# A change to a kernel

A Trainium2 kernel in raw Bass. Each change is traced through the code before it is run; then its result is given, and at the end why.

## The inputs

From the reference program:

~~~python
D_MODEL = 1024
BATCH = 1
SEQ = 1024
DEPTH = 2
DEC_BATCH = 1
DEC_SEQ = 32
PAST_LEN = 1024
CHUNK = 64
QBLOCK = 128
D_MIX = D_MODEL
M_HEADS = 8
M_DK = 64
M_DV = 64
M_WIDTH = M_HEADS * M_DV
A_HEADS = 8
NOPE_DIM = 64
ROPE_DIM = 32
V_DIM = 64
A_WIDTH = A_HEADS * V_DIM
Q_RANK = 256
KV_RANK = 256
ROPE_THETA = 10000.0
D_FF = -(-8 * D_MODEL // (3 * 256)) * 256
RMS_EPS = 1e-6
F_BIAS_INIT = 3.0
ATTN_SCALE = (NOPE_DIM + ROPE_DIM) ** -0.5
IN_SIZES = (M_HEADS * M_DK, M_HEADS * M_DK, M_WIDTH, M_WIDTH, 2 * M_HEADS, Q_RANK, KV_RANK, ROPE_DIM)
D_IN = 2 * M_HEADS * M_DK + 2 * M_WIDTH + 2 * M_HEADS + Q_RANK + KV_RANK + ROPE_DIM
kernel_name = "hymba_mlstm_mla_streaming_step"
_drawn_inputs = setup_inputs
def setup_inputs(seed: int = 0) -> dict:
    key = jax.random.key(seed)
    ks = jax.random.split(key, 24)
    f32 = jnp.float32
    def nrm(k, shape, scale):
        return jax.random.normal(k, shape, f32) * scale
    def gain(k, shape):
        return 1.0 + 0.05 * jax.random.normal(k, shape, f32)
    b_gates = jnp.concatenate([nrm(ks[8], (DEPTH, M_HEADS), 0.1),
                               F_BIAS_INIT + nrm(ks[9], (DEPTH, M_HEADS), 0.5)], axis=-1)
    return {
        "x_prompt": nrm(ks[0], (BATCH, SEQ, D_MODEL), 1.0),
        "x_sample": nrm(ks[1], (DEC_BATCH, DEC_SEQ, D_MODEL), 1.0),
        "cache_ckv": nrm(ks[2], (DEPTH, DEC_BATCH, PAST_LEN, KV_RANK), 1.0),
        "cache_krope": nrm(ks[3], (DEPTH, DEC_BATCH, PAST_LEN, ROPE_DIM), 1.0),
        "state_mlstm_C": nrm(ks[4], (DEPTH, DEC_BATCH, M_HEADS, M_DK, M_DV), 0.5),
        "state_mlstm_n": nrm(ks[5], (DEPTH, DEC_BATCH, M_HEADS, M_DK), 0.5),
        "state_mlstm_m": nrm(ks[6], (DEPTH, DEC_BATCH, M_HEADS), 1.0),
        "g_pre_mix": gain(ks[10], (DEPTH, D_MODEL)),
        "g_post_mix": gain(ks[11], (DEPTH, D_MODEL)),
        "g_pre_ffn": gain(ks[12], (DEPTH, D_MODEL)),
        "g_post_ffn": gain(ks[13], (DEPTH, D_MODEL)),
        "w_in": nrm(ks[7], (DEPTH, D_MODEL, D_IN), D_MODEL ** -0.5),
        "b_gates": b_gates,
        "g_mlstm_head": gain(ks[14], (DEPTH, M_WIDTH)),
        "g_q_norm": gain(ks[15], (DEPTH, Q_RANK)),
        "w_uq": nrm(ks[16], (DEPTH, Q_RANK, A_HEADS * (NOPE_DIM + ROPE_DIM)), Q_RANK ** -0.5),
        "g_kv_norm": gain(ks[17], (DEPTH, KV_RANK)),
        "w_ukv": nrm(ks[18], (DEPTH, KV_RANK, A_HEADS * (NOPE_DIM + V_DIM)), KV_RANK ** -0.5),
        "w_out": nrm(ks[19], (DEPTH, D_MIX, D_MODEL), D_MIX ** -0.5),
        "w_ffn_in": nrm(ks[20], (DEPTH, D_MODEL, 2 * D_FF), D_MODEL ** -0.5),
        "w_ffn_out": nrm(ks[21], (DEPTH, D_FF, D_MODEL), D_FF ** -0.5),
    }
def setup_inputs(seed=0):
    import zlib
    import numpy as np
    out = dict(_drawn_inputs(seed))
    spreads = {}
    factors = {'g_q_norm': 4.183}
    for name, (base, spread) in spreads.items():
        noise = np.random.default_rng([zlib.crc32(name.encode()), seed]).standard_normal(out[name].shape)
        drawn = base * np.exp(spread * noise) if base else spread * noise
        out[name] = jnp.asarray(drawn.astype(out[name].dtype))
    for name, factor in factors.items():
        out[name] = (out[name] * factor).astype(out[name].dtype)
    return out
~~~

## The kernel

This version passes the check below. Parts that the changes do not touch are left out, as marked.

~~~python
from contextlib import ExitStack
import concourse.bass as bass
from concourse import mybir
F32 = mybir.dt.float32
F32R = mybir.dt.float32r
ALU = mybir.AluOpType
ACT = mybir.ActivationFunctionType
AX = mybir.AxisListType.X
P = 128
D = 1024
KT = D // P
SEQ, DEC, PAST = 1024, 32, 1024
T = SEQ + DEC
# ... lines 14 to 16 left out
HEADS, HD = 8, 64
PAIRS = HEADS // 2
# ... lines 19 to 24 left out
TP = CH * P
CG = 3
KEYS = T + PAST
HB = HD + 1
# ... lines 29 to 31 left out
SCALE = float(96) ** -0.5
NEG = -1e30
COL_Q, COL_K, COL_V, COL_O, COL_G = 0, 512, 1024, 1536, 2048
# ... lines 35 to 53 stand in the diff
MAX_BLOCKS = [(_i, _k, min(_k + BANK, (_i + 1) * P)) for _i in range(SEQ // P) for _k in range(0, (_i + 1) * P, BANK)]
NM = len(MAX_BLOCKS)
def encoder_step(nc, a, o):
    with ExitStack() as ctx:
# ... lines 58 to 61 left out
        def home(name, col, cols, dt=F32, rows=P):
            return nc.alloc_sbuf_tensor_at(name, [rows, cols], dt, offset=base + 4 * col)
# ... lines 64 to 68 left out
        def sem(name):
            return ctx.enter_context(nc.semaphore(name))
        X = sb("residual", KT * T)
        Y = sb("branch", KT * T)
        STAGE = place[0]
        HH, HL = sb("act_hi", KT * T, F32R), sb("act_lo", KT * T, F32R)
# ... lines 75 to 83 left out
        UROW = sb("b_minus_m", TP, rows=8)
        TRIG = home("trig", UCOL, T)[64:128, :]
        IDN = sb("identity", P)
# ... lines 87 to 100 left out
        PS = ctx.enter_context(nc.psum_tensor("acc", [P, 8 * BANK], F32))
        x_spill = nc.dram_tensor("x_spill", [P, KT * T], F32, kind="Internal").ap()
        def bank(b, w, rows=(0, P), off=0):
            return PS[rows[0]:rows[1], b * BANK + off:b * BANK + off + w]
        def pset(s, rows=(0, P)):
            return PS[rows[0]:rows[1], 3 * s * BANK:3 * (s + 1) * BANK].rearrange("p (n c) -> p n c", n=3)[:, :, 0:TG]
        def by(ap, n):
            return ap.rearrange("p (n c) -> p n c", n=n)
# ... lines 109 to 114 left out
        def yt(k):
            return Y[:, k * T:(k + 1) * T]
        QT, KTT, VT, OM = X[:, 0:TP], X[:, TP:2 * TP], X[:, 2 * TP:3 * TP], X[:, 3 * TP:3 * TP + T]
# ... lines 118 to 121 left out
        def cs(c, rows=(0, P), cols=(0, 2 * HB)):
# ... lines 123 to 126 left out
        QTS = (QT, Y[:, 4 * T:4 * T + TP])
        KTS = (KTT, Y[:, 4 * T + TP:4 * T + 2 * TP])
# ... lines 129 to 136 left out
        CQH, CQL = home("cq_hi", STAGE, 2 * T, F32R), home("cq_lo", STAGE + 2 * T, 2 * T, F32R)
        CKH, CKL = home("ckv_hi", STAGE + 4 * T, 2 * T, F32R), home("ckv_lo", STAGE + 6 * T, 2 * T, F32R)
        HEAD0, HEAD1 = STAGE + 8 * T, STAGE + 8 * T + 4 * SEQ
        QH = [home(f"q_hi{i}", c, SEQ, F32R) for i, c in enumerate((HEAD0, HEAD1))]
        QL = [home(f"q_lo{i}", c + SEQ, SEQ, F32R) for i, c in enumerate((HEAD0, HEAD1))]
        KH = [home(f"k_hi{i}", c + 2 * SEQ, SEQ, F32R) for i, c in enumerate((HEAD0, HEAD1))]
        KL = [home(f"k_lo{i}", c + 3 * SEQ, SEQ, F32R) for i, c in enumerate((HEAD0, HEAD1))]
        NAT, QA = home("latent_rows", HEAD1, CH * 288), home("sample_absorbed", HEAD1 + CH * 288, 512)
        OCH, OCL = home("sample_latent_hi", HEAD1 + CH * 288, 512, F32R), home("sample_latent_lo", HEAD1 + CH * 288 + 512, 512, F32R)
        CKN = home("cache_krope_rows", HEAD1 + 4 * SEQ, 256)
# ... lines 147 to 154 stand in the diff
        KRF = Y[64:96, 6 * T:6 * T + KEYS]
        KRRAW = 7 * T
        VN = X[:, 0:8 * 768]
# ... lines 158 to 166 left out
        slab_free = [sem(f"slab_free{i}") for i in range(3)]
        tile_done = sem("tile_done")
        emptied = [sem("set_emptied0"), sem("set_emptied1")]
        x_ready, x_spilled, x_back = sem("x_ready"), sem("x_spilled"), sem("x_back")
        in_turned, in_taken = sem("in_turned"), sem("in_taken")
# ... lines 172 to 178 stand in the diff
        mixer_cleared = sem("mixer_cleared")
        state_loaded, state_stored, states_ready = sem("state_loaded"), sem("state_stored"), sem("states_ready")
        chain_done, vx_tail, kv_turned, vx_ready, kw_ready, upd_ready = sem("chain_done"), sem("vx_tail"), sem("kv_turned"), sem("vx_ready"), sem("kw_ready"), sem("upd_ready")
        u_split, u_ready, pt_ready = sem("u_split"), sem("u_ready"), sem("pt_ready")
# ... lines 183 to 185 left out
        cache_loaded, rows_known = sem("cache_loaded"), sem("rows_known")
# ... lines 187 to 213 left out
        def _(sp):
# ... lines 215 to 219 left out
            def slab(l, slot, use, source):
                sp.wait_ge(raw_free[slot], l * RAW_USES[slot] + use + 1)
# ... lines 222 to 224 left out
                sp.dma_start(dst, source).then_inc(raw_landed[slot], 16)
            for l in range(LAYERS):
                one = bass.ds(l, 1)
                sp.wait_ge(raw_free[0], l * RAW_USES[0] + 1)
                g = RAW[:, 0:SLAB].rearrange("p (k c) -> p k c", k=KT)
                for dst, src, n in ((0, COL_G, 8), (32, COL_G + 8, 8), (64, COL_KR, 32), (96, COL_KR + 16, 16), (112, COL_KR, 16)):
                    sp.dma_start(g[:, :, dst:dst + n], w_in[one, :, :, src:src + n].rearrange("l p k c -> (l p) k c")).then_inc(gate_raw_landed, 16)
                def pair_slab(p, i):
                    col = (COL_Q, COL_K, COL_V, COL_O)[i]
                    slab(l, i % 2, RAW_PAIRS[i % 2] + 2 * p + i // 2, w_in[one, :, :, bass.ds(p * P + col, P)])
                def latent_slab(i):
                    slab(l, i % 2, RAW_LATENT[i % 2] + i // 2, w_in[one, :, :, COL_CQ + i * P:COL_CQ + (i + 1) * P])
                def store_states(p):
                    for cn, nn, c in (("C_prompt", "n_prompt", 8), ("C_sample", "n_sample", 9)):
                        for h in range(2):
                            r, j = (64 * h, 64 * h + 64), HB * h
                            sp.dma_start(o[cn][one, 0, bass.ds(2 * p + h, 1), :, :].rearrange("l h d e -> (l h d) e"), cs(c, r, (j, j + HD)))\
# ... lines 242 to 248 stand in the diff
                        pair_slab(p + 1, i)
                    sp.wait_ge(chain_done, l * PAIRS + p + 1)
                    pair_slab(p + 1, 3)
# ... lines 252 to 254 left out
                sp.wait_ge(chain_done, (l + 1) * PAIRS)
                latent_slab(3)
                store_states(PAIRS - 1)
                for k in range(2):
                    sp.wait_ge(raw_free[k], l * RAW_USES[k] + RAW_UQ[k] + 1)
                    hs = RAW[:, k * SLAB:(k + 1) * SLAB].rearrange("p (h c) -> p h c", h=HEADS)
                    for dst, src, n in ((0, 0, 96), (96, 80, 16), (112, 64, 16)):
                        sp.dma_start(hs[:, :, dst:dst + n], w_uq[one, :, k, :, src:src + n].rearrange("l p h c -> (l p) h c")).then_inc(uq_landed[k], 16)
# ... lines 263 to 287 left out
        def _(pool):
# ... lines 289 to 291 left out
            def split(l, slot, use, landed, count, to=None, to_use=None):
                to, to_use = (slot, use) if to is None else (to, to_use)
                pool.wait_ge(landed, count)
                pool.wait_ge(slab_free[to], l * SPLIT_USES[to] + to_use + 1)
                raw = RAW[:, slot * SLAB:(slot + 1) * SLAB]
                hi, lo = slab_parts(to, 0, SLAB)
                pool.tensor_tensor(hi, raw, ONES[:, 0:1].broadcast_to([P, SLAB]), ALU.mult)
                pool.drain()
                pool.tensor_tensor(lo, raw, hi, ALU.subtract).then_inc(slab_ready[to], 1)
# ... lines 301 to 318 stand in the diff
                pool.wait_ge(csq_added, l * 2 + 1)
                pool.tensor_tensor(W2[64:128, T:2 * T], Y[64:128, KRRAW:KRRAW + T], TRIG, ALU.mult).then_inc(kr_mul, 1)
                pool.drain()
                wide = lambda t: t.rearrange("p (s h c) -> p s h c", s=2, h=HEADS)
                for k in range(2):
                    pool.wait_ge(raw_landed[k], (l * RAW_PLAIN + RAW_UKV[k] - (2 - k) + 1) * 16)
                    for e in range(2):
                        raw = RAW[:, k * SLAB:(k + 1) * SLAB].rearrange("p (h s c) -> p s h c", s=2, h=HEADS)[:, e]
                        hi, lo = wide(WKH[:, k * SLAB:(k + 1) * SLAB])[:, e], wide(WKL[:, k * SLAB:(k + 1) * SLAB])[:, e]
                        pool.tensor_tensor(hi, raw, ONES[:, 0:1].unsqueeze(2).broadcast_to([P, HEADS, HD]), ALU.mult)
# ... lines 329 to 348 left out
                def lo_parts(h):
                    hd = l * HEADS + h
                    pool.wait_ge(qhi_ready, hd + 1)
                    pool.tensor_tensor(QL[h % 2][0:96], QF, QH[h % 2][0:96], ALU.subtract).then_inc(q_split, 1)
                    pool.drain()
                    pool.wait_ge(khi_ready, hd + 1)
                    pool.tensor_tensor(KL[h % 2][0:64], KF[h % 2], KH[h % 2][0:64], ALU.subtract).then_inc(k_split, 1)
# ... lines 356 to 371 left out
                with pool.Fori(0, KT // 2) as m:
                    for i in range(2):
# ... lines 374 to 380 stand in the diff
                        to, use = FFN_STEPS[i]
                        plain_split(l, slot, (u1 if slot else u0 + 1) + 3 * g + i // 2, 2 - slot, to, use + 2 * g)
                for i, (to, use) in enumerate(FFN_LAST):
                    slot = (i + 1) % 2
                    plain_split(l, slot, (u1 if slot else u0 + 1) + 3 * (FG - 1) + i // 2, 2 - slot, to, use)
        @block.tensor
        def _(pe):
# ... lines 388 to 391 left out
            def wait_slab(l, slot, use):
                pe.wait_ge(slab_ready[slot], l * SPLIT_USES[slot] + use + 1)
            def wait_set(l, s, use):
                pe.wait_ge(emptied[s], l * SET_USES[s] + use + 1)
            def product_step(l, slot, slot_use, s, set_use, k, frees=()):
                frees = list(frees)
                if k == 0:
                    wait_slab(l, slot, slot_use)
                    wait_set(l, s, set_use)
                wh, wl = slab_parts(slot, k * P, (k + 1) * P)
                for n in range(NG):
                    x = slice(k * T + n * TG, k * T + (n + 1) * TG)
                    out = bank(3 * s + n, TG)
                    mm = pe.matmul(out, wh, HH[:, x], start=k == 0, stop=False)
                    if k == 0 and frees:
                        mm.then_inc(slab_free[frees.pop(0)], 1)
                    pe.matmul(out, wl, HH[:, x], start=False, stop=False)
                    mm = pe.matmul(out, wh, HL[:, x], start=False, stop=k == KT - 1)
                return mm
            def product(l, slot, slot_use, s, set_use, frees=(), ready=None):
                for k in range(KT):
                    if ready is not None:
# ... lines 414 to 426 stand in the diff
                    mm = pe.matmul(bank(n, TG), ONES[:, :], total[:, n * TG:(n + 1) * TG], start=True, stop=True)
                mm.then_inc(ms_ready, 1)
# ... lines 429 to 436 left out
            for c in range(CH):
# ... lines 438 to 441 left out
                for k in range(KT):
                    src = Y[:, c * D + k * P:c * D + (k + 1) * P] if c < CH - 1 else W2[0:DEC, k * P:(k + 1) * P]
                    mm = pe.transpose(bank(2 * (c % 4), w, off=k * P), src, IDN[0:w, 0:w])
                mm.then_inc(in_turned, 1)
# ... lines 446 to 454 stand in the diff
                        mm = product_step(l, i % 2, SLAB_PAIRS[i % 2] + 2 * p + i // 2, 0, SET_PAIRS + 4 * p + i, k,
                                          frees=(1 - i % 2,) if i else ())
                        if k == KT - 1:
                            mm.then_inc(tile_done, 1)
                def mlstm(p, par):
                    u = l * PAIRS + p
                    pe.wait_ge(mout_done, u * 3 + 1)
                    wait_set(l, 0, SET_PAIRS + 4 * p + 3)
# ... lines 463 to 467 left out
                    pe.transpose(bank(7, P, off=P), KTS[par][:, last], IDN[:, :]).then_inc(kv_turned, 1)
                    for c in range(CH - 1):
                        mm = pe.transpose(PS[:, 5 * BANK + c * P:5 * BANK + (c + 1) * P], KTS[par][:, c * P:(c + 1) * P], IDN[:, :])
                    mm.then_inc(kv_turned, 1)
                    fill(p + 1, 0, 3)
# ... lines 473 to 477 left out
                    mm.then_inc(upd_ready, 1)
                    fill(p + 1, 3, 6)
# ... lines 480 to 488 stand in the diff
                    pe.wait_ge(states_ready, u + 1)
                    u_rows(0)
                    for g in range(3):
# ... lines 492 to 517 left out
                        fill(p + 1, f + 4, f + 8)
                        pe.wait_ge(hn_ready, n + 1)
                        for c in range(CG):
                            mm = pe.transpose(bank(6, P, off=c * P), HBUF[:, c * P:(c + 1) * P], IDN[:, :])
# ... lines 522 to 535 stand in the diff
                mlstm(1, 1)
                mlstm(2, 0)
                mlstm(PAIRS - 1, 1)
                pe.wait_ge(mout_done, l * PAIRS * 3 + PAIRS * 3 + 1)
                mean_square(l, 1, csq_added, l * 2 + 1)
                pe.wait_ge(cache_loaded, (l + 1) * 32)
                for kt in range(2):
                    for t in range(8):
                        mm = pe.transpose(PS[:, 3 * BANK + (kt * 8 + t) * P:3 * BANK + (kt * 8 + t + 1) * P],
                                          CN[:, t * 256 + kt * P:t * 256 + (kt + 1) * P], IDN[:, :])
# ... lines 546 to 563 left out
                def q_head(h):
# ... lines 565 to 569 left out
                    if h == HEADS - 1:
                        pe.drain().then_inc(slab_free[0], 1)
                        pe.drain().then_inc(slab_free[1], 1)
# ... lines 573 to 585 left out
                def turn_max(h, b):
                    pe.wait_ge(max_ready, l * HEADS + h + 1)
                    pe.transpose(bank(b, P, (0, 16)), MAXT[:, :], IDN[:, :]).then_inc(m_turned, 1)
                pe.wait_ge(kr_full, l + 1)
                pe.wait_ge(lat_ready, l * 4 + 2)
                wait_slab(l, 0, SLAB_UQ[0])
                wait_slab(l, 1, SLAB_UQ[1])
# ... lines 593 to 600 left out
                for c in range(CH):
# ... lines 602 to 607 left out
                    pe.transpose(bank(b, ROPE, (0, w), 2 * P), KRF[:, c * P:c * P + w], IDN[64:96, 64:96]).then_inc(nat_turned, 1)
# ... lines 609 to 661 left out
                for k in range(2):
                    for t in range(9):
                        w = P if t < 8 else DEC
                        rows = CN[:, t * 256 + k * P:t * 256 + (k + 1) * P] if t < 8 else NAT[0:DEC, 8 * 288 + k * P:8 * 288 + (k + 1) * P]
# ... lines 666 to 727 left out
                with pe.Fori(0, KT // 2) as m:
                    product(l, 0, SLAB_OUT[0] + m, 0, SET_OUT[0] + m, ready=lambda k: pe.wait_ge(mix_ready, l * KT + k + 1)).then_inc(tile_done, 1)
                    product(l, 1, SLAB_OUT[1] + m, 1, SET_OUT[1] + m, frees=(0,)).then_inc(tile_done, 1)
                    pe.drain().then_inc(slab_free[1], 1)
                mean_square(l, 3, sq_added, l * SUMS + SUMS_OF[2])
                sum_squares(l, 2)
                def inner(step, s, set_use, frees, ready=None):
                    slot, use = step
                    product(l, slot, use, s, set_use, frees, ready).then_inc(tile_done, 1)
                def outer(g, slots, s0, set_uses, frees):
                    for slot, use in slots:
                        wait_slab(l, slot, use)
                    pe.wait_ge(ff_ready, (l * FG + g + 1) * 2)
                    for m in range(KT):
                        s = (s0 + m) % 2
                        wait_set(l, s, set_uses[s] + m // 2)
                        for j in range(2):
                            wh, wl = slab_parts(slots[j][0], m * P, (m + 1) * P)
                            for n in range(NG):
# ... lines 747 to 749 left out
                                if m == j == n == 0:
                                    mm.then_inc(slab_free[frees], 1)
                                pe.matmul(out, wl, RH[:, x], start=False, stop=False)
                                mm = pe.matmul(out, wh, RL[:, x], start=False, stop=j == 1)
                        mm.then_inc(tile_done, 1)
# ... lines 755 to 771 stand in the diff
                mean_square(l, 5, sq_added, l * SUMS + SUMS_OF[4])
            pe.wait_ge(x_ready, (LAYERS + 1) * KT)
            for c in range(CH):
# ... lines 775 to 777 left out
                for k in range(KT):
                    mm = pe.transpose(bank(2 * (c % 4), P, (0, w), k * P), X[:, k * T + c * P:k * T + c * P + w], IDN[:, :])
                mm.then_inc(out_turned, 1)
        @block.scalar
        def _(act):
            def square(l, i, k, src):
                act.activation(W2[:, (k % 2) * T:(k % 2 + 1) * T], src, ACT.Square).then_inc(sq_ready, 1)
            def squares_of_x(l, i, ready):
                for k in range(KT):
                    act.wait_ge(ready, l * KT + k + 1)
# ... lines 788 to 790 left out
            def rstd(l, i, width, out=RS):
# ... lines 792 to 794 left out
                act.activation(out[:, 0:T], out[:, 0:T], ACT.Exp, scale=-0.5).then_inc(rs_ready, 1)
            def hi_of_h(l, i):
                for k in range(KT):
                    act.wait_ge(scaled, l * 2 * KT + i * KT + k + 1)
                    act.activation(HH[:, k * T:(k + 1) * T], yt(k), ACT.Copy).then_inc(hi_ready, 1)
            act.dma_start(IDN[:, :], a["identity"]).then_inc(const_loaded, 16)
# ... lines 801 to 830 left out
            with act.Fori(0, LAYERS) as l:
                one = bass.ds(l, 1)
# ... lines 833 to 840 stand in the diff
                    for i in range(a // KT, b // KT):
                        act.wait_ge(tile_done, l * TILES + TILE_PAIRS + 4 * p + i + 1)
                        if isinstance(p, int) and p == PAIRS:
                            dst, func, scale = X[:, i * T:(i + 1) * T], ACT.Copy, 1.0
                        else:
                            dst, func, scale = ((QTS[par], ACT.Copy, 1.0), (KTS[par], ACT.Copy, HD ** -0.5), (VT, ACT.Copy, 1.0),
                                                (OMS[par], ACT.Sigmoid, 1.0))[i]
                        act.activation(by(dst[:, 0:T], 3), pset(0), func, scale=scale).then_inc(emptied[0], 1)
                act.wait_ge(f_ready, l + 1)
                act.activation(gt(3, 0, T), gt(2, 0, T), ACT.Exp)
# ... lines 851 to 857 stand in the diff
                act.activation(X[32:40, G4:G4 + TP], gt(4), ACT.Exp).then_inc(gate_exps, 1)
                act.activation(X[64:72, G4:G4 + TP], gt(2), ACT.Exp, scale=-1.0).then_inc(gate_exps, 1)
                act.activation(X[96:104, G4:G4 + TP], gt(0), ACT.Copy).then_inc(gate_exps, 1)
                with nc.allow_non_contiguous_dma("last m of each head"):
                    act.dma_start(o["m_prompt"][one, 0, :].rearrange("l h -> h l"), SMALL[0:8, 7:8], allow_slow_non_contiguous=True).then_inc(m_stored, 16)
                    act.dma_start(o["m_sample"][one, 0, :].rearrange("l h -> h l"), SMALL[0:8, 8:9], allow_slow_non_contiguous=True).then_inc(m_stored, 16)
                def mlstm(p, par):
                    u = l * PAIRS + p
# ... lines 866 to 869 left out
                    act.activation(vx[:, CH - 1:CH], bank(7, P).rearrange("p (c h e) -> p c h e", c=1, h=2), ACT.Copy).then_inc(vx_tail, 1)
                    act.activation(vx[:, 0:CH - 1], PS[:, 3 * BANK:5 * BANK].rearrange("p (c h e) -> p c h e", c=CH - 1, h=2), ACT.Copy).then_inc(vx_ready, 1)
# ... lines 872 to 889 left out
                    for g in range(3):
                        n = u * 3 + g
                        f = 6 + 8 * g
                        fill(p + 1, 1 - par, f, f + 4)
# ... lines 894 to 896 left out
                        act.activation(SMALL[:, 48:54], SMALL[:, 48:54], ACT.Ln, bias=CONST[:, 0:1], scale=1.0 / HD)
                        act.drain()
# ... lines 899 to 905 stand in the diff
                mlstm(PAIRS - 1, 1)
                act.wait_ge(mout_done, (l + 1) * PAIRS * 3 + 1)
                act.dma_start(CKN[:, :].rearrange("p (t c) -> p t c", t=8),
                              a["cache_krope"][one, 0, :, :].rearrange("l (t p) c -> p (l t) c", p=P)).then_inc(cache_loaded, 16)
# ... lines 910 to 916 left out
                act.activation(CT.rearrange("p (k c) -> p k c", k=2)[:, :, DEC:T], by(PS[:, 3 * BANK:7 * BANK], 2), ACT.Copy).then_inc(cache_taken, 1)
                for i in range(2):
                    if i == 1:
                        rstd(l, 2, RANK, LRS[1])
                    for j in range(2):
                        act.wait_ge(lat_scaled, l * 4 + 2 * i + j + 1)
                        act.activation((CQH, CKH)[i][:, j * T:(j + 1) * T], X[:, (2 * i + j) * T:(2 * i + j + 1) * T], ACT.Copy).then_inc(lat_hi, 1)
                act.wait_ge(wuk_turned, l + 1)
                act.activation(WUKT, PS[0:64, 3 * BANK:7 * BANK], ACT.Copy).then_inc(wuk_taken, 1)
                act.wait_ge(state_stored, (l + 1) * PAIRS * 128 + 16)
                def q_nope_part(h):
# ... lines 928 to 931 left out
                    act.activation(QF[0:64], PS[0:64, 0:SEQ], ACT.Copy).then_inc(q_nope, 1)
                def q_hi_part(h):
                    act.drain()
                    act.wait_ge(qf_ready, l * HEADS + h + 1)
                    act.activation(QH[h % 2][0:96], QF, ACT.Copy).then_inc(qhi_ready, 1)
                def k_hi_part(h):
                    act.wait_ge(kf_ready, l * HEADS + h + 1)
                    act.activation(KH[h % 2][0:64], KF[h % 2], ACT.Copy).then_inc(khi_ready, 1)
                q_nope_part(0)
                act.wait_ge(sq_proj, l + 1)
                act.activation(QS[0:64, :], bank(2, 256, (0, 64)), ACT.Copy).then_inc(sq_nope, 1)
                act.wait_ge(kr_full, l + 1)
                act.activation(KH[0][64:96], KRF[:, 0:SEQ], ACT.Copy).then_inc(krope_hi, 1)
                for c in range(CH):
                    w = P if c < CH - 1 else DEC
                    act.wait_ge(nat_turned, l * CH + c + 1)
                    act.activation(NAT[0:w, c * 288:(c + 1) * 288], bank(3 + c % 4, 288, (0, w)), ACT.Copy).then_inc(nat_staged, 1)
                q_hi_part(0)
                act.wait_ge(nat_staged, (l + 1) * CH)
                rows = NAT[:, 0:(CH - 1) * 288].rearrange("p (c e) -> p c e", c=CH - 1)
                last = (CH - 1) * 288
                act.dma_start(o["new_ckv_prompt"][one, 0, :, :].rearrange("l (c t) e -> t (l c) e", t=P), rows[:, :, 0:RANK]).then_inc(nat_stored, 16)
                act.dma_start(o["new_krope_prompt"][one, 0, :, :].rearrange("l (c t) e -> t (l c) e", t=P), rows[:, :, RANK:288]).then_inc(nat_stored, 16)
                act.dma_start(o["new_ckv_sample"][one, 0, :, :].rearrange("l t c -> (l t) c"), NAT[0:DEC, last:last + RANK]).then_inc(nat_stored, 16)
                act.dma_start(o["new_krope_sample"][one, 0, :, :].rearrange("l t c -> (l t) c"), NAT[0:DEC, last + RANK:last + 288]).then_inc(nat_stored, 16)
# ... lines 957 to 959 left out
                for kt in range(0, 8, 2):
# ... lines 961 to 963 left out
                    act.activation(v4[:, kt, :, 128:192], src[:, :, 1], ACT.Copy).then_inc(v_even, 1)
# ... lines 965 to 971 left out
                act.activation(PT9[0:DEC, P:2 * P], bank(2, P, (0, DEC)), ACT.Copy).then_inc(pt_second, 1)
                act.wait_ge(ss_mixed, l + 1)
                act.activation(OCH[:, :], bank(7, 512), ACT.Copy).then_inc(oc_hi, 1)
# ... lines 975 to 981 left out
                for h in range(HEADS):
                    hd, n = l * HEADS + h, h + 1
                    for b in range(NB):
# ... lines 985 to 988 left out
                        act.activation(PR[b % 4][:, 0:q1 - q0], bank(3 + b % 3, q1 - q0), ACT.Exp, scale=SCALE).then_inc(p_exp, 1)
# ... lines 990 to 993 left out
                        if n == 1 and b == 3:
                            act.wait_ge(attn_out, l + 1)
                            act.wait_ge(nat_stored, (l + 1) * 64)
                            act.activation(KH[1][64:96], KRF[:, 0:SEQ], ACT.Copy).then_inc(krope_hi, 1)
# ... lines 998 to 1007 left out
                for k in range(KT):
                    act.activation(HH[:, k * T:(k + 1) * T], yt(k), ACT.Copy).then_inc(mix_hi, 1)
                with act.Fori(0, KT // 2) as m:
                    for i in range(2):
                        act.wait_ge(emptied[i], l * SET_USES[i] + SET_OUT[i] + m + 2)
# ... lines 1013 to 1018 left out
                act.wait_ge(tile_done, l * TILES + TILE_FFN + 1)
                act.activation(by(W2[:, 0:T], 3), pset(0), ACT.Silu).then_inc(emptied[0], 1)
                with act.Fori(0, FG - 1) as g:
                    base = l * TILES + TILE_FFN + 12 * g
                    act.wait_ge(tile_done, base + 3)
                    act.wait_ge(ff_ready, (l * FG + g) * 2 + 1)
                    act.activation(by(W2[:, T:2 * T], 3), pset(0), ACT.Silu).then_inc(emptied[0], 1)
                    act.wait_ge(tile_done, base + 5)
                    act.activation(by(W2[:, 0:T], 3), pset(0), ACT.Silu).then_inc(emptied[0], 1)
                act.wait_ge(tile_done, l * TILES + TILE_FFN + 12 * (FG - 1) + 3)
                act.wait_ge(ff_ready, (l * FG + FG - 1) * 2 + 1)
                act.activation(by(W2[:, T:2 * T], 3), pset(0), ACT.Silu).then_inc(emptied[0], 1)
                act.preload_act_table_set("natural_log_exp_and_others")
                for m in range(KT):
                    s = m % 2
                    act.wait_ge(emptied[s], (l + 1) * SET_USES[s] + 1 - (KT // 2 - 1 - m // 2))
# ... lines 1035 to 1045 left out
            act.wait_ge(state_stored, 16 + 128 * PAIRS * LAYERS)
            act.wait_ge(nat_stored, 64 * LAYERS)
        @block.vector
        def _(dve):
            def add_square(l, i, k, n):
                dve.drain()
                dve.wait_ge(sq_ready, (l * 4 + i) * KT + k + 1)
                dve.tensor_tensor(SS[:, :], SS[:, :], W2[:, n * T:(n + 1) * T], ALU.add).then_inc(sq_added, 1)
            def normed(l, i, norm):
# ... lines 1055 to 1063 stand in the diff
                       .then_inc(scaled, 1)
                    if k >= 1:
                        lo(k - 1)
                lo(KT - 1)
            def residual(l, norm, gain, signal):
                dve.wait_ge(rs_ready, l * NORMS + norm + 1)
                for k in range(KT):
                    dve.scalar_tensor_tensor(out=yt(k), in0=yt(k), scalar=GN[:, bass.ds((l * 4 + gain) * KT + k, 1)], in1=RS[:, :],
                                             op0=ALU.mult, op1=ALU.mult)
                    dve.drain()
                    dve.tensor_tensor(xt(k), xt(k), yt(k), ALU.add).then_inc(signal, 1)
            for s in range(2):
                dve.memset(SH[:, s * SLAB:(s + 1) * SLAB].bitcast(F32), 0.0).then_inc(slab_free[s], 1)
                dve.memset(RS[:, 32 + 8 * s:40 + 8 * s], 0.0).then_inc(emptied[s], 1)
            dve.memset(RH[:, 2 * T:2 * T + SLAB].bitcast(F32), 0.0).then_inc(slab_free[2], 1)
# ... lines 1079 to 1099 left out
            with dve.Fori(0, LAYERS) as l:
# ... lines 1101 to 1104 left out
                dve.wait_ge(tile_done, l * TILES + 1)
# ... lines 1106 to 1108 left out
                dve.tensor_copy(g3(1), pset(0, (32, 40))).then_inc(emptied[0], 1)
# ... lines 1110 to 1132 left out
                dve.tensor_tensor(gt(0), gt(0), gt(3), ALU.subtract)
                dve.drain()
                dve.tensor_copy(SMALL[0:8, 21:28], SMALL[0:8, 0:7])
                dve.tensor_tensor(SMALL[0:8, 10:19], SMALL[0:8, 10:19], SMALL[0:8, 0:9], ALU.subtract)
                dve.drain()
                dve.tensor_tensor(SMALL[0:8, 30:39], SMALL[0:8, 10:19], SMALL[0:8, 20:29], ALU.add)
                c9 = lambda ap: ap.rearrange("p (c t) -> p c t", c=CH)
                over = lambda ap: ap.unsqueeze(2).broadcast_to([8, CH, P])
                dve.tensor_tensor(c9(gt(1)), c9(UROW[:, :]), over(SMALL[0:8, 20:29]), ALU.add)
                dve.tensor_tensor(c9(gt(4)), c9(gt(0)), over(SMALL[0:8, 10:19]), ALU.add)
                dve.drain()
                dve.memset(SMALL[0:8, 60:61], 0.0).then_inc(args_ready, 1)
                dve.tensor_copy(UHI[:, :], UROW[:, :])
                dve.tensor_copy(IDR[:, :], IDN[:, :])
                dve.tensor_copy(CMR[:, :], CM[:, :])
                dve.drain()
                dve.tensor_tensor(ULO[:, :], UROW[:, :], UHI[:, :], ALU.subtract).then_inc(u_split, 1)
                dve.wait_ge(gate_turned, l + 1)
                dve.tensor_copy(N4[:, :].rearrange("p (c q h) -> p c q h", c=CH, q=4),
                                PS[:, 3 * BANK:3 * BANK + TP].rearrange("p (c q h) -> p c q h", c=CH, q=4)[:, :, :, 0:8])
                dve.tensor_copy(DEC_ALL[:, :], bank(6, PAIRS * CH))
                dve.drain()
                dve.memset(SMALL[0:8, 60:61], 0.0).then_inc(gates_ready, 1)
                for t in (*QTS, *KTS, VT):
                    dve.memset(t[:, T:TP], 0.0)
# ... lines 1158 to 1162 left out
                def mlstm(p, par):
# ... lines 1164 to 1173 left out
                    dve.tensor_tensor(kw[:, CH - 1:CH], bank(7, P, off=P).rearrange("p (c h e) -> p c h e", c=1, h=2),
                                      per_token(1, CH - 1, CH, HD), ALU.mult).then_inc(kw_ready, 1)
                    dve.wait_ge(upd_ready, u + 1)
                    dve.wait_ge(state_stored, u * 128 + 16)
                    dve.tensor_tensor(X[:, C0 + 2 * HB:C0 + 10 * 2 * HB].rearrange("p (g c e) -> p g c e", g=3, c=3),
                                      PS[:, 3 * BANK:6 * BANK].rearrange("p (g r) -> p g r", g=3)[:, :, 0:6 * HB].rearrange("p g (c e) -> p g c e", c=3),
                                      BM[:, :].unsqueeze(1).unsqueeze(1).broadcast_to([P, 3, 3, 2 * HB]), ALU.mult).then_inc(states_ready, 1)
# ... lines 1181 to 1190 left out
                    for g in range(3):
# ... lines 1192 to 1216 left out
                        dve.tensor_reduce(SMALL[:, 48:54], SQ.rearrange("p (c e) -> p c e", c=6), AX, ALU.add).then_inc(ms_head, 1)
# ... lines 1218 to 1289 left out
                dve.tensor_tensor(QS[64:96, :], W2[64:96, T:T + 256], W2[96:128, T:T + 256], ALU.add).then_inc(sq_rope, 1)
# ... lines 1291 to 1319 left out
                dve.tensor_tensor(OCL[:, :], bank(7, 512), OCH[:, :], ALU.subtract).then_inc(oc_lo, 1)
# ... lines 1321 to 1347 left out
                for k in range(KT):
                    dve.wait_ge(mix_hi, l * KT + k + 1)
                    dve.tensor_tensor(HL[:, k * T:(k + 1) * T], yt(k), HH[:, k * T:(k + 1) * T], ALU.subtract).then_inc(mix_ready, 1)
                dve.memset(SS[:, :], 0.0)
                dve.drain()
                with dve.Fori(0, KT // 2) as m:
                    for i in range(2):
                        dve.wait_ge(tile_done, l * TILES + TILE_OUT + 2 * m + i + 1)
                        dve.tensor_copy(by(Y[:, bass.ds((2 * m + i) * T, T)], 3), pset(i)).then_inc(emptied[i], 1)
                        add_square(l, 1, 2 * m + i, i)
                dve.wait_ge(x_back, (l + 1) * 16)
                residual(l, 3, 1, mid_ready)
# ... lines 1360 to 1366 stand in the diff
                    w, f = slice(j * T, (j + 1) * T), slice(j * T, (j + 1) * T)
                    dve.wait_ge(tile_done, tile + 1)
                    dve.wait_ge(emptied[0], gate_emptied)
                    dve.tensor_tensor(by(W2[:, w], 3), pset(1), by(W2[:, w], 3), ALU.mult).then_inc(emptied[1], 1)
                    dve.drain()
                    dve.tensor_copy(RH[:, f], W2[:, w])
                    dve.drain()
                    dve.tensor_tensor(RL[:, f], W2[:, w], RH[:, f], ALU.subtract).then_inc(ff_ready, 1)
                def outer(tile, s0, last=False):
                    for m in range(KT):
                        s = (s0 + m) % 2
                        dve.wait_ge(tile_done, tile + m + 1)
                        dve.tensor_tensor(by(yt(m), 3), pset(s), by(yt(m), 3), ALU.add).then_inc(emptied[s], 1)
# ... lines 1380 to 1448 left out
~~~

## The check

Each version is built for the chip and then run in the instruction-level simulator with its race detector on. The run must end, and the outputs must be finite and agree with the reference within bounds. A version can fail by a data race, a semaphore race, a deadlock, NaN or inf, wrong values, a read of memory that it has not written, or a refusal by the build. The simulator fills memory that was never written with NaN and refuses most reads of bytes that still belong to an earlier tile.

## Change 1, to the kernel above

~~~diff
--- before.py
+++ after.py
@@ -35,19 +35,18 @@
 COL_CQ, COL_CKV, COL_KR = 2064, 2320, 2576
 RAW_PAIRS, RAW_LATENT, RAW_UQ, RAW_UKV, RAW_OUT, RAW_FFN = (1, 0), (9, 8), (11, 10), (12, 11), (13, 12), (17, 16)
 RAW_USES, RAW_PLAIN = (50, 49), 48
-SLAB_PAIRS, SLAB_LATENT, SLAB_UQ, SLAB_OUT, SLAB_FFN = (1, 0), (9, 8), (11, 10), (12, 11), (16, 15)
-SPLIT_USES = (38, 37, 22)
-FFN_STEPS = ((1, 15), (2, 0), (0, 17), (1, 16), (2, 1), (0, 18))
-FFN_LAST = ((1, 35), (2, 20), (0, 37), (1, 36), (2, 21))
-SET_PAIRS, SET_OUT, SET_FFN = 1, (21, 0), (25, 4)
-SET_USES = (91, 70)
+SLAB_PAIRS, SLAB_LATENT, SLAB_UQ, SLAB_OUT, SLAB_FFN = (0, 0), (8, 8), (10, 10), (11, 11), (15, 15)
+SPLIT_USES = (37, 37, 23)
+FFN_STEPS = ((1, 15), (2, 1), (0, 16), (1, 16), (2, 2), (0, 17))
+FFN_LAST = ((1, 35), (2, 21), (0, 36), (1, 36), (2, 22))
+SET_PAIRS, SET_OUT, SET_FFN = 0, (20, 1), (24, 5)
+SET_USES = (90, 71)
 TILES = 161
 TILE_PAIRS, TILE_LATENT, TILE_OUT, TILE_FFN = 1, 17, 21, 29
 NORMS = 6
 SUMS = 2 * (KT - 1) + 2 * KT
 SUMS_OF = (0, KT - 1, 2 * KT - 1, 3 * KT - 2, SUMS)
-LO_POOL = (1, 3, 5)
-LO_DVE = (0, 2, 4, 6, 7)
+FIRST_PAIR = ((1, 1, 0), (0, 2, 0), (2, 0, 1), (3, 1, 1))
 KROWS, MROWS = 112, 104
 BLOCKS = [(_kt, _kt * P, 512) for _kt in range(4)] + [(_kt, max(512, _kt * P), SEQ) for _kt in range(8)]
 NB, NHALF = len(BLOCKS), 4
@@ -147,8 +146,8 @@
         W0 = STAGE + 16 * T
         WKH, WKL = home("w_ukv_hi", W0, 2 * SLAB, F32R), home("w_ukv_lo", W0 + 2 * SLAB, 2 * SLAB, F32R)
         CN = home("cache_ckv_rows", W0 + 4 * SLAB, 2048)
-        UHI, ULO = home("u_hi", W0, TP, F32R, 8), home("u_lo", W0 + TP, TP, F32R, 8)
-        IDR, CMR = home("identity_r", W0 + 2 * TP, P, F32R), home("causal_r", W0 + 2 * TP + P, P, F32R)
+        UHI, ULO = home("u_hi", W0, TP, F32R)[0:8, :], home("u_lo", W0, TP, F32R)[32:40, :]
+        IDR, CMR = home("identity_r", W0 + TP, P, F32R), home("causal_r", W0 + TP + P, P, F32R)
         CT = Y[:, 4 * T:6 * T]
         PTT = Y[:, 4 * T:4 * T + 2048]
         QS, PT9 = home("sample_q", N4COL, 256), home("sample_p_new", N4COL, 256)
@@ -172,7 +171,7 @@
         sq_ready, sq_added = sem("sq_ready"), sem("sq_added")
         csq_ready, csq_added = sem("csq_ready"), sem("csq_added")
         ms_ready, rs_ready = sem("ms_ready"), sem("rs_ready")
-        scaled, hi_ready, h_ready, h_ready_pool = sem("scaled"), sem("hi_ready"), sem("h_ready"), sem("h_ready_pool")
+        scaled, hi_ready, h_ready = sem("scaled"), sem("hi_ready"), sem("h_ready")
         f_ready, softplus_ready, args_ready = sem("f_ready"), sem("softplus_ready"), sem("args_ready")
         gate_exps, gate_turned, gates_ready = sem("gate_exps"), sem("gate_turned"), sem("gates_ready")
         m_stored = sem("m_stored")
@@ -242,7 +241,7 @@
                               .then_inc(state_stored, 16)
                             sp.dma_start(o[nn][one, 0, bass.ds(2 * p + h, 1), :].rearrange("l h d -> (l h d)").unsqueeze(1), cs(c, r, (j + HD, j + HB)))\
                               .then_inc(state_stored, 16)
-                for i in range(4):
+                for i, _, _ in FIRST_PAIR:
                     pair_slab(0, i)
                 for p in range(PAIRS - 1):
                     for i in range(3):
@@ -301,18 +300,15 @@
                 pool.drain().then_inc(raw_free[slot], 1)
             def plain_split(l, slot, use, skipped=0, to=None, to_use=None):
                 split(l, slot, use, raw_landed[slot], (l * RAW_PLAIN + use - skipped + 1) * 16, to, to_use)
-            def before_norm(l, i):
-                for k in LO_POOL:
-                    pool.wait_ge(hi_ready, (l * 2 + i) * KT + k + 1)
-                    pool.tensor_tensor(HL[:, k * T:(k + 1) * T], yt(k), HH[:, k * T:(k + 1) * T], ALU.subtract).then_inc(h_ready_pool, 1)
             with pool.Fori(0, LAYERS) as l:
                 split(l, 0, 0, gate_raw_landed, (l + 1) * 16 * 5)
-                before_norm(l, 0)
-                with pool.Fori(0, PAIRS) as p:
+                for i, to, use in FIRST_PAIR:
+                    plain_split(l, i % 2, RAW_PAIRS[i % 2] + i // 2, 1 - i % 2, to, use)
+                with pool.Fori(0, PAIRS - 1) as p:
                     for i in range(4):
-                        plain_split(l, i % 2, RAW_PAIRS[i % 2] + 2 * p + i // 2, 1 - i % 2)
+                        plain_split(l, i % 2, RAW_PAIRS[i % 2] + 2 + 2 * p + i // 2, 1 - i % 2, i % 2, SLAB_PAIRS[i % 2] + 2 + 2 * p + i // 2)
                 for i in range(4):
-                    plain_split(l, i % 2, RAW_LATENT[i % 2] + i // 2, 1 - i % 2)
+                    plain_split(l, i % 2, RAW_LATENT[i % 2] + i // 2, 1 - i % 2, i % 2, SLAB_LATENT[i % 2] + i // 2)
                 for k in range(2):
                     split(l, k, RAW_UQ[k], uq_landed[k], (l + 1) * 48, k, SLAB_UQ[k])
                 pool.wait_ge(tile_done, l * TILES + TILE_OUT)
@@ -374,7 +370,6 @@
                         plain_split(l, i, RAW_OUT[i] + m, 2 - i, i, SLAB_OUT[i] + m)
                 u0, u1 = RAW_FFN
                 plain_split(l, 0, u0, 2, 0, SLAB_FFN[0])
-                before_norm(l, 1)
                 with pool.Fori(0, FG - 1) as g:
                     for i in range(6):
                         slot = (i + 1) % 2
@@ -414,13 +409,8 @@
                         ready(k)
                     mm = product_step(l, slot, slot_use, s, set_use, k, frees)
                 return mm
-            def h_tile(l, i):
-                def wait(k):
-                    if k in LO_POOL:
-                        pe.wait_ge(h_ready_pool, (l * 2 + i) * len(LO_POOL) + LO_POOL.index(k) + 1)
-                    else:
-                        pe.wait_ge(h_ready, (l * 2 + i) * len(LO_DVE) + LO_DVE.index(k) + 1)
-                return wait
+            def wait_tile(l, i, k):
+                pe.wait_ge(h_ready, (l * 2 + i) * KT + k + 1)
             def mean_square(l, i, summed, count, total=SS):
                 pe.wait_ge(summed, count)
                 for n in range(NG):
@@ -446,9 +436,16 @@
             pe.wait_ge(in_taken, CH)
             with pe.Fori(0, LAYERS) as l:
                 sum_squares(l, 0)
-                mm = product(l, 0, 0, 0, 0, ready=h_tile(l, 0))
-                mm.then_inc(tile_done, 1)
+                for k in range(KT):
+                    wait_tile(l, 0, k)
+                    gate = product_step(l, 0, 0, 0, 0, k)
+                    keys = product_step(l, 1, 0, 1, 0, k)
+                gate.then_inc(tile_done, 1)
+                keys.then_inc(tile_done, 1)
                 pe.drain().then_inc(slab_free[0], 1)
+                pe.drain().then_inc(slab_free[1], 1)
+                def first_pair(i, slot, slot_use, set_use, frees):
+                    product(l, slot, slot_use, 0, set_use, frees).then_inc(tile_done, 1)
                 def fill(p, a, b):
                     for t in range(a, b):
                         i, k = t // KT, t % KT
@@ -480,9 +477,9 @@
                     def u_rows(g):
                         t = slice(g * 3 * P, (g + 1) * 3 * P)
                         for h in range(2):
-                            row = IDR[0:8, 2 * p + h:2 * p + h + 1].broadcast_to([8, P])
-                            pe.matmul(bank(3 + h, 3 * P), row, UHI[:, t], start=True, stop=False)
-                            pe.matmul(bank(3 + h, 3 * P), row, ULO[:, t], start=False, stop=False)
+                            rows = [IDR[r:r + 8, r + 2 * p + h:r + 2 * p + h + 1].broadcast_to([8, P]) for r in (0, 32)]
+                            pe.matmul(bank(3 + h, 3 * P), rows[0], UHI[:, t], start=True, stop=False)
+                            pe.matmul(bank(3 + h, 3 * P), rows[1], ULO[:, t], start=False, stop=False)
                             mm = pe.matmul(by(bank(3 + h, 3 * P), 3), IDR[:, :], CMR[:, :].unsqueeze(1).broadcast_to([P, 3, P]), start=False, stop=True)
                         mm.then_inc(u_ready, 1)
                     pe.wait_ge(u_split, l + 1)
@@ -522,14 +519,16 @@
                         mm.then_inc(ht_ready, 1)
                     fill(p + 1, 30, 32)
                     pe.drain().then_inc(slab_free[1], 1)
-                fill(0, 0, 2 * KT)
+                first_pair(0, 2, 0, 1, ())
                 pe.wait_ge(gate_exps, l * 4 + 4)
+                wait_set(l, 1, 1)
                 for c in range(CH):
                     mm = pe.transpose(PS[:, 3 * BANK + c * P:3 * BANK + (c + 1) * P], X[:, G4 + c * P:G4 + (c + 1) * P], IDN[:, :])
                 for j in range(PAIRS):
                     mm = pe.matmul(bank(6, CH, off=j * CH), SEL[:, j * P:(j + 1) * P], SMALL[0:8, 40:40 + CH], start=True, stop=True)
                 mm.then_inc(gate_turned, 1)
-                fill(0, 2 * KT, 4 * KT)
+                first_pair(2, 0, 1, 2, (2,))
+                first_pair(3, 1, 1, 3, (0,))
                 pe.drain().then_inc(slab_free[1], 1)
                 pe.wait_ge(gates_ready, l + 1)
                 mlstm(0, 0)
@@ -755,17 +754,21 @@
                     for slot, _ in slots:
                         pe.drain().then_inc(slab_free[slot], 1)
                 s0, s1 = SET_FFN
-                inner((0, SLAB_FFN[0]), 0, s0, (), h_tile(l, 1))
+                for k in range(KT):
+                    wait_tile(l, 1, k)
+                    gate = product_step(l, 0, SLAB_FFN[0], 0, s0, k)
+                    up = product_step(l, 1, SLAB_FFN[1], 1, s1, k)
+                gate.then_inc(tile_done, 1)
+                up.then_inc(tile_done, 1)
                 pe.drain().then_inc(slab_free[0], 1)
                 with pe.Fori(0, FG - 1) as g:
                     step = [(slot, use + 2 * g) for slot, use in FFN_STEPS]
-                    inner(step[0], 1, s1 + 6 * g, ())
                     inner(step[1], 0, s0 + 1 + 6 * g, (1,))
                     inner(step[2], 1, s1 + 1 + 6 * g, (2,))
                     inner(step[3], 0, s0 + 2 + 6 * g, (0,))
                     outer(g, step[4:6], 1, (s0 + 3 + 6 * g, s1 + 2 + 6 * g), 1)
+                    inner((FFN_STEPS[0][0], FFN_STEPS[0][1] + 2 * g + 2), 1, s1 + 6 + 6 * g, ())
                 n6 = 6 * (FG - 1)
-                inner(FFN_LAST[0], 1, s1 + n6, ())
                 inner(FFN_LAST[1], 0, s0 + 1 + n6, (1,))
                 inner(FFN_LAST[2], 1, s1 + 1 + n6, (2,))
                 outer(FG - 1, FFN_LAST[3:5], 0, (s0 + 2 + n6, s1 + 2 + n6), 0)
@@ -833,8 +836,6 @@
                 act.preload_act_table_set("natural_log_exp_and_others")
                 squares_of_x(l, 0, x_ready)
                 act.dma_start(x_spill, X[:, :]).then_inc(x_spilled, 16)
-                act.dma_start(CN[:, :].rearrange("p (t c) -> p t c", t=8),
-                              a["cache_ckv"][one, 0, :, :].rearrange("l (t p) c -> p (l t) c", p=P)).then_inc(cache_loaded, 16)
                 rstd(l, 0, D)
                 hi_of_h(l, 0)
                 def fill(p, par, a, b):
@@ -851,7 +852,10 @@
                 act.drain()
                 act.activation(gt(3, 0, T), gt(3, 0, T), ACT.Ln, bias=CONST[0:8, 1:2]).then_inc(softplus_ready, 1)
                 act.wait_ge(x_spilled, (l + 1) * 16)
-                fill(0, 0, 0, KT)
+                act.wait_ge(tile_done, l * TILES + 2)
+                act.activation(by(KTT[:, 0:T], 3), pset(1), ACT.Copy, scale=HD ** -0.5).then_inc(emptied[1], 1)
+                act.wait_ge(tile_done, l * TILES + 3)
+                act.activation(by(QT[:, 0:T], 3), pset(0), ACT.Copy).then_inc(emptied[0], 1)
                 act.wait_ge(args_ready, l + 1)
                 act.activation(SMALL[0:8, 40:40 + CH], SMALL[0:8, 30:30 + CH], ACT.Exp)
                 act.activation(X[0:8, G4:G4 + TP], gt(1), ACT.Exp).then_inc(gate_exps, 1)
@@ -899,7 +903,9 @@
                         act.activation(SMALL[:, 48:54], SMALL[:, 48:54], ACT.Exp, scale=-0.5).then_inc(rr_ready, 1)
                         fill(p + 1, 1 - par, f + 4, f + 8)
                     fill(p + 1, 1 - par, 30, 32)
-                fill(0, 0, KT, 4 * KT)
+                fill(0, 0, 2 * KT, 4 * KT)
+                act.dma_start(CN[:, :].rearrange("p (t c) -> p t c", t=8),
+                              a["cache_ckv"][one, 0, :, :].rearrange("l (t p) c -> p (l t) c", p=P)).then_inc(cache_loaded, 16)
                 mlstm(0, 0)
                 mlstm(1, 1)
                 mlstm(2, 0)
@@ -1055,9 +1061,8 @@
                 dve.wait_ge(rs_ready, l * NORMS + norm + 1)
                 gain = 0 if i == 0 else 2
                 def lo(k):
-                    if k in LO_DVE:
-                        dve.wait_ge(hi_ready, l * 2 * KT + i * KT + k + 1)
-                        dve.tensor_tensor(HL[:, k * T:(k + 1) * T], yt(k), HH[:, k * T:(k + 1) * T], ALU.subtract).then_inc(h_ready, 1)
+                    dve.wait_ge(hi_ready, l * 2 * KT + i * KT + k + 1)
+                    dve.tensor_tensor(HL[:, k * T:(k + 1) * T], yt(k), HH[:, k * T:(k + 1) * T], ALU.subtract).then_inc(h_ready, 1)
                 for k in range(KT):
                     dve.scalar_tensor_tensor(out=yt(k), in0=xt(k),
                                              scalar=GN[:, bass.ds((l * 4 + gain) * KT + k, 1)], in1=RS[:, :], op0=ALU.mult, op1=ALU.mult)\
@@ -1360,7 +1365,6 @@
                 dve.drain()
                 normed(l, 1, 4)
                 dve.drain()
-                dve.wait_ge(h_ready_pool, (l + 1) * 2 * len(LO_POOL))
                 dve.memset(Y[:, :], 0.0)
                 dve.memset(SS[:, :], 0.0)
                 def inner(g, j, tile, gate_emptied):
~~~

### Trace

1. The diff, in its order.
- Constants: keys of pair 0 move to PSUM set 1; Q goes to slab slot 2; `SPLIT_USES`, `SET_USES` and the FFN tables are renumbered. `FIRST_PAIR` replaces `LO_POOL` and `LO_DVE`.
- `UHI`/`ULO` share columns at `W0`, on partitions 0:8 and 32:40; `IDR`/`CMR` move down to `W0 + TP`.
- `h_ready_pool` is removed.
- SP loads pair 0 as K, Q, V, O.
- Pool drops `before_norm` and splits pair 0 per `FIRST_PAIR`.
- PE interleaves gate and keys, and FFN gate and up; `u_rows` uses row offsets 0 and 32; FFN `step[0]` moves to the loop end.
- Act empties K (set 1), then Q; the `CN` load moves later.
- DVE makes all `HL` tiles; its `h_ready_pool` wait goes.

2. Slab counts. Slot 0: gate 0, V 1, pairs 1 to 3 give 2..7, latent 8..9, UQ 10, OUT 11..14, FFN from 15. Slot 1: K 0, O 1, then 2..7, and the same sequence after that. PE asks `SLAB_PAIRS[i%2] + 2*p + i//2`: p=1 gives 2 and 3. Pool's loop p=0 gives `0 + 2 + 0` = 2. With FG = 2816/256 = 11, slot 0 ends at 36 and slot 1 at 36 (37 uses each). Slot 2 has Q at 0 and FFN 1..22, so 23. All three match `SPLIT_USES`.

3. Slab frees. The gate/keys drains free slots 0 and 1. `first_pair(2, 0, 1, 2, (2,))` frees slot 2 on its first matmul, and matmuls complete in program order, so Q's reads are done. `first_pair(3, ..., (0,))` frees V's slot, and a drain frees O's. O's split waits for `slab_free[1]` >= 2, which the keys drain meets. No cycle forms.

4. Raw slabs. Order K, Q, V, O uses raw slots 1, 0, 0, 1. `RAW_PAIRS[i%2] + i//2` gives 0, 1, 2, 1. For Q the landing count is (1-1+1)*16 = 16, for V 32. Order within each raw slot is unchanged.

5. Set counts. Set 0: gate 0, Q 1, V 2, O 3, pairs and latent up to 19, OUT 20..23, FFN 24. Set 1: keys 0, OUT 1..4, FFN 5. FFN for g=0 uses set 1 at 5 (up), 6, 7..10, then the moved inner at `s1 + 6` = 11. For g=9 the moved inner is 5+60 = 65; the tail takes 66 and 67..70, a total of 71. Set 0's tail ends at 24+65 = 89, a total of 90. The moved inner's slab use is 15+2g+2, and 35 at g=9, which was `FFN_LAST[0]`. Its slot 1 was freed by `outer(..., 1)`.

6. `mlstm(0)` waits `wait_set(l, 0, SET_PAIRS + 4*p + 3)`, so `emptied[0]` >= 4 at l=0: initial 1, gate, Q, V. V is therefore in SBUF before it is transposed. Act's OUT wait for i=1 is `1 + m + 2`: at m=0, initial + keys + first OUT = 3. It agrees.

7. `tile_done` order is gate 1, keys 2, Q 3, V 4, O 5. Act waits 2 for K, 3 for Q, then `fill(0, 0, 2*KT, 4*KT)` waits 4 and 5. `gate.then_inc` is attached to the gate's own last matmul. Q needs `emptied[0]` >= 2, which DVE's gate copy gives. Act reaches `args_ready` after Q, while DVE does not wait for Q. The chain progresses.

8. PSUM banks 3..5 after keys: may the gate transposes overwrite them before Act copies K? `wait_set(l, 1, 1)` waits for `emptied[1]` >= l*71+2, and that increment sits on the K copy. Closed. Layer entry is covered by use 0's wait, and the input transposes by `pe.wait_ge(in_taken, CH)`.

9. Slot 2 memory. Its high half is `RH[:, 2*T:2*T + SLAB]`. The allocations of RH and RL are left out; their extent (two times 3136 columns) fits the W0 region. Placed there, slot 2 high is W0+2112..3136 and low is W0+5248..6272. `CMR` ends at W0+1152+256 = W0+1408, clear of it; the old end W0+2560 would have overlapped. `CN` covers W0+4096..6144 and overlaps slot 2 low. Its DMA now follows Act's wait for tile 5, after Q's reads. Closed on that layout.

10. Does removal of `before_norm(l, 1)` let Pool write slot 2 over `WKL` or `CN` too early? `slab_free[2]` is already 2 since pair 0. But the same Pool queue first splits slot 1 use 15, waiting for `slab_free[1]` >= 16, which comes from the last `pe.drain()` of the OUT loop. All attention matmuls precede that. The wait that goes is replaced by this one.

11. The other lost wait is `h_ready_pool` before `memset(Y)`. Pool no longer reads `yt`. Act's reads are covered because `lo(KT - 1)` waits for all eight `hi_ready` increments. `h_ready` counts KT per norm: `(l*2+i)*KT+k+1`, 8 for the last tile at l=0, i=0. DVE writes all eight.

12. Early write to `KTT` (X[TP:2TP]): the spill is covered by `x_spilled`, the norm's reads by tile 2. Pad clears touch only columns T:TP. Where `gt` lives is left out, so an overlap with KTT cannot be settled; nothing printed shows one.

13. `ULO` operands. The subtract reads two inputs starting at partition 0 and writes at 32; only unequal input quadrants matter for the Vector hang rule. `UHI` is drained first. The matmul takes `IDR[32:40, 32+2p+h]` and `ULO[32:40]`, both at 32, a legal row-tile start. The diagonal one is at row 32+2p+h, so the same head row is chosen.

14. Do the two u matmuls collide? Both write `bank(3 + h, 3 * P)`, one from rows 0:8 and one from rows 32:40, back to back with no wait. The Trainium skill's PSUM page says different row tiles may not write one bank at the same time, and such writes in one bank and quadrant raise a collision on silicon. These are same-queue TensorE writes; matmuls start and complete in program order, with start differences of a few ns, so real overlap is possible. In-order accumulation gives the right value, high plus low. Whether the race detector treats one queue's pair as unordered is not settled by a printed line. This is the open hazard.

15. `CN` count: both cache DMAs add 16 and PE waits `(l + 1) * 32`, the full sum. SBUF growth is none.

16. Weighing. Counters, frees, tiles and memory reuse all balance, and no deadlock or value error appears. The riskiest certain-looking access, slot 2 low against the `CN` load, is closed by the waits in `fill(0, 0, 2 * KT, 4 * KT)`. What remains is step 14, a bank conflict between row tiles, followed by the unseen `gt` placement. The forecast is that the version passes, with a data race as the main alternative.

Verdict before the run: it passes the check (chance of passing: 68 in 100).

### Result

The version failed with a data race.

~~~text
PsumBankConflict: PSUM bank conflict (core 0): PE WRITE(acc) and the earlier PE WRITE(acc) both use PSUM bank 3, partitions 0-31, and nothing orders them: the earlier instruction is PE instruction #551 and engine PE is only synchronized with PE instructions through #523. PSUM collision: two Tensor Engine matmuls from different row tiles (stationary operands at SBUF partitions 0 and 32, tiling mode 32x128) write the same PSUM bank quadrant (partitions 0-127 and 0-127) without ordering. The PE array runs different row tiles of one tiling mode concurrently; on trn2 this is NRT error 1004 (PSUM_COLLISION) at 4 or more fp32 columns per matmul and silently wrong sums at 1-2 columns.
Prior Instruction I-1738 :  PE Matmult wait:S[states_ready]>=R[PE_tmp_1696] out=[dt.float32@acc_set+1536:[[4096, 128], [1, 384]]] in=[dt.float32r@u_hi_99_set:[[1152, 8], [1, 384]], dt.float32r@identity_r_101_set:[[128, 8], [0, 128]]] start_tensor_calc=True stop_tensor_calc=False tile_size=(32, 128) tile_position=(0, 0) 
Current Instruction I-1739 :  PE Matmult out=[dt.float32@acc_set+1536:[[4096, 128], [1, 384]]] in=[dt.float32r@u_lo_100_set+36864:[[1152, 8], [1, 384]], dt.float32r@identity_r_101_set+4128:[[128, 8], [0, 128]]] start_tensor_calc=False stop_tensor_calc=False tile_size=(32, 128) tile_position=(32, 0) 
~~~

## Trying a fix

Step 14 found it: in `u_rows`, #551, the `u_lo` matmul at tile position (32, 0), meets the unordered `u_hi` matmul at (0, 0) in bank 3. Both need row tile 0; `ULO` then needs its own columns, written after Q's slot 2 reads.

~~~diff
--- before.py
+++ after.py
@@ -147,5 +147,5 @@
         WKH, WKL = home("w_ukv_hi", W0, 2 * SLAB, F32R), home("w_ukv_lo", W0 + 2 * SLAB, 2 * SLAB, F32R)
         CN = home("cache_ckv_rows", W0 + 4 * SLAB, 2048)
-        UHI, ULO = home("u_hi", W0, TP, F32R)[0:8, :], home("u_lo", W0, TP, F32R)[32:40, :]
+        UHI, ULO = home("u_hi", W0, TP, F32R, 8), home("u_lo", W0 + TP + 2 * P, TP, F32R, 8)
         IDR, CMR = home("identity_r", W0 + TP, P, F32R), home("causal_r", W0 + TP + P, P, F32R)
         CT = Y[:, 4 * T:6 * T]
@@ -478,7 +478,7 @@
                         t = slice(g * 3 * P, (g + 1) * 3 * P)
                         for h in range(2):
-                            rows = [IDR[r:r + 8, r + 2 * p + h:r + 2 * p + h + 1].broadcast_to([8, P]) for r in (0, 32)]
-                            pe.matmul(bank(3 + h, 3 * P), rows[0], UHI[:, t], start=True, stop=False)
-                            pe.matmul(bank(3 + h, 3 * P), rows[1], ULO[:, t], start=False, stop=False)
+                            row = IDR[0:8, 2 * p + h:2 * p + h + 1].broadcast_to([8, P])
+                            pe.matmul(bank(3 + h, 3 * P), row, UHI[:, t], start=True, stop=False)
+                            pe.matmul(bank(3 + h, 3 * P), row, ULO[:, t], start=False, stop=False)
                             mm = pe.matmul(by(bank(3 + h, 3 * P), 3), IDR[:, :], CMR[:, :].unsqueeze(1).broadcast_to([P, 3, P]), start=False, stop=True)
                         mm.then_inc(u_ready, 1)
@@ -1152,4 +1152,5 @@
                 dve.tensor_copy(CMR[:, :], CM[:, :])
                 dve.drain()
+                dve.wait_ge(tile_done, l * TILES + 3)
                 dve.tensor_tensor(ULO[:, :], UROW[:, :], UHI[:, :], ALU.subtract).then_inc(u_split, 1)
                 dve.wait_ge(gate_turned, l + 1)
~~~

Both matmuls now start at partition 0, as in the passing kernel. `ULO` spans W0+1408 to W0+2560 and likely overlaps slot 2's high half; the wait for tile 3 puts its write after Q's reads. Q needs only its slab and the earlier gate copy, so no cycle forms. `CN` starts at W0+4096, clear of `ULO`. The remaining risk is a second fault hidden behind the first, in the left-out `gt` placement or the moved loads. Chance of passing: 80 in 100.

The patched version passed the check.

The run confirms the cure; the patched version was not run on a chip. It gives up the columns shared by `UHI` and `ULO`, and the added tile 3 wait, not tested alone, rests on left-out `RH` lines. The cause ties "#551" to `u_lo`; it is the earlier, `u_hi` matmul. "Both need row tile 0" is too narrow: one common row tile suffices. "Q needs only its slab and the earlier gate copy" leaves out the keys product, which is queued before it.

## Why change 1 failed

TensorE queue order does not order two row tiles of one tiling mode that write one bank quadrant; the message states it, and the Trainium skill's PSUM page agrees. Before the change both stationary operands had 8 rows at partition 0, hence one row tile, where queue order suffices. A chip would be harmed too: the same page gives error 1004 at four or more fp32 columns per matmul, and each of these writes 384.

The trace in hindsight. Step 14 reached the exact pair and quoted the right rule, then went wrong. It said "In-order accumulation gives the right value" and left the detector's view "not settled by a printed line". It granted that "real overlap is possible" without counting that overlap as the fault. The Trainium skill's TensorE page says that matmuls in different row groups run concurrently, with starts about 4 ns apart. The printed `for r in (0, 32)`, the shared `bank(3 + h, 3 * P)` and the missing wait were enough.

Step 13 called partition 32 "a legal row-tile start". That is true of each operand alone and says nothing about the pair. Step 16 then ranked a conflict certain on every pass through `u_rows` below a pass.

Step 9 closed the slot 2 overlap on an assumed placement of `RH` and `RL`, so its column figures are conditional, and so is the need for the wait in the patched version. The slab, set and `tile_done` numbers of steps 2, 5 and 7 hold.

To carry over. When a change moves a matmul's operands to another 32-partition start, compare the row tiles of all unsynchronized matmuls that write the same PSUM bank quadrant. PE queue order does not protect two different row tiles of one tiling mode there.
